# A change to a kernel

A Trainium2 kernel in raw Bass. Each change is traced through the code before it is run; then its result is given, and at the end why.

## The inputs

From the reference program:

~~~python
D_MODEL = 1024
BATCH = 1
SEQ = 256
DEPTH = 2
DEC_BATCH = 8
DEC_SEQ = 1
PAST_LEN = 2048
PAGE_SIZE = 128
N_EVEN = (DEPTH + 1) // 2
N_ODD = DEPTH // 2
MIX_WIDTH = D_MODEL
GLA_HEADS = 4
GLA_VALUE = MIX_WIDTH // 2
GLA_DV = GLA_VALUE // GLA_HEADS
GLA_DK = GLA_DV // 2
GLA_LOWRANK = 16
GATE_NORMALIZER = 16.0
GLA_CHUNK = 64
CONV_CH = MIX_WIDTH - GLA_VALUE
CONV_K = 3
IN0_WIDTHS = (GLA_HEADS * GLA_DK, GLA_HEADS * GLA_DK, GLA_VALUE, GLA_VALUE, GLA_LOWRANK,
              CONV_CH, CONV_CH, CONV_CH)
IN0_DIM = sum(IN0_WIDTHS)
S5_WIDTH = D_MODEL
S5_GROUP = 16
S5_GROUPS = S5_WIDTH // S5_GROUP
S5_STATE = 64
D_FF = 11 * 256
N_EXPERTS = 8
TOP_K = 2
D_FF_EXPERT = 7 * D_MODEL // 2
EPS = 1e-6
kernel_name = "hybrid_gla_shortconv_s5_moe_decode_step"
~~~

The reference program's inputs, by name, type and shape:

~~~text
x_prompt: float32 [1, 256, 1024]
x_sample: float32 [8, 1, 1024]
c_prompt: float32 [1, 1024]
c_sample: float32 [8, 1024]
state_gla: float32 [8, 1, 4, 64, 128]
state_conv: float32 [8, 1, 2, 512]
state_s5_re: float32 [8, 1, 64, 64]
state_s5_im: float32 [8, 1, 64, 64]
w_ada: float32 [2, 1024, 6144]
b_ada: float32 [2, 6144]
g_norm: float32 [2, 4, 1024]
w_in0: float32 [1, 1024, 3088]
w_gate_up: float32 [1, 16, 256]
b_gate_up: float32 [1, 256]
g_head_norm: float32 [1, 128]
w_conv: float32 [1, 3, 512]
w_out0: float32 [1, 1024, 1024]
w_ffn_gate: float32 [1, 1024, 2816]
w_ffn_up: float32 [1, 1024, 2816]
w_ffn_down: float32 [1, 2816, 1024]
w_in1: float32 [1, 1024, 1024]
s5_a_re: float32 [1, 64, 64]
s5_a_im: float32 [1, 64, 64]
s5_log_dt: float32 [1, 64]
s5_b_re: float32 [1, 64, 64, 16]
s5_b_im: float32 [1, 64, 64, 16]
s5_c_re: float32 [1, 64, 16, 64]
s5_c_im: float32 [1, 64, 16, 64]
s5_d: float32 [1, 64, 16]
w_glu: float32 [1, 1024, 2048]
w_router: float32 [1, 1024, 8]
w_exp_gate: float32 [1, 8, 1024, 3584]
w_exp_up: float32 [1, 8, 1024, 3584]
w_exp_down: float32 [1, 8, 3584, 1024]
~~~

## The kernel

This version passes the check below. Parts that the changes do not touch are left out, as marked.

~~~python
from contextlib import ExitStack
import numpy as np
import concourse.bass as bass
from concourse import mybir
ALU = mybir.AluOpType
ACT = mybir.ActivationFunctionType
AX = mybir.AxisListType
F32 = mybir.dt.float32
F32R = mybir.dt.float32r
I32 = mybir.dt.int32
P = 128
D = 1024
KT = D // P
# ... lines 14 to 21 left out
QUAD = 32
# ... lines 23 to 104 left out
def hybrid_trunk(nc, x_prompt, x_sample, c_prompt, c_sample, state_gla, state_conv, state_s5_re, state_s5_im,
# ... lines 106 to 109 left out
    with ExitStack() as ctx:
# ... lines 111 to 113 left out
        def sem(name):
            return ctx.enter_context(nc.semaphore(name))
        ring = [sb(f"ring{i}", [P, PIECE]) for i in range(RING)]
        with ExitStack() as plain:
            plain_hi, plain_lo = ([plain.enter_context(nc.sbuf_tensor(f"plain_{n}{i}", [P, HALF], F32)) for i in range(3)]
# ... lines 119 to 129 left out
        csT = sb("csT", [P, KT, QUAD])
# ... lines 131 to 134 left out
        ident = sb("ident", [P, P])
# ... lines 136 to 142 left out
        group_mask = sb("group_mask", [P, 2])
# ... lines 144 to 153 left out
        bank = [ctx.enter_context(nc.psum_tensor(f"bank{i}", [P, W], F32)) for i in range(8)]
# ... lines 155 to 168 left out
        def bview(ap, shape, *dims):
            for d in dims:
                ap = ap.unsqueeze(d)
            return ap.broadcast_to(shape)
# ... lines 173 to 207 left out
        b_steps = [view(5808 + 2048 * i, S5T, 4, 16) for i in range(2)]
        s_out_rows = view(5808, 4, P)
        s5_rows = view(7920, 16, P, rows=S5T)
        b_raw = view(9968, 2, W)
        c_now = view(9968, 2, S5T, 16)
        cols = view(10992, 8, S5T)
        steps_t = view(11248, CHUNKS)
        s_last = view(11312, 2, S5T)
        s_state = view(11376, 2, NS, S5T)
        s_in = view(11888, 2, NS, S5T)
        log_dt = view(12080, 4, rows=S5T)
        d_col = view(12400, S5T)
        not_first = view(12432, CHUNKS)
        hT_flat = hT[:, :, :].rearrange("p a b -> p (a b)")
        c_raw = shaped(hT_flat[:, 0:1024], (2, S5T, 16))
        s_rows = shaped(hT_flat[:, 1024:1536], (2, TP))
        s_tmp = shaped(hT_flat[:, 1536:2048], (2, NS, S5T))
        c_steps = [shaped(w[2][:, :], (S5T, 4, 16)) for w in (plain_hi, plain_lo)]
        turn_cos = shaped(fT_flat[:, 0:2048], (KT, 4, CHUNKS))
        turn_sin = shaped(sq_flat[:, 0:2048], (KT, 4, CHUNKS))
        pads, mats = plain_hi[0:2], plain_lo[0:2]
        turns, turn_tmp = (shaped(w[1][:, :], (S5T, CHUNKS)) for w in (plain_hi, plain_lo))
        b_pad = [shaped(x[:, 0:1024], (2, 4, P)) for x in pads]
        c_pad = [shaped(x[:, 1024:2048], (2, 4, P)) for x in pads]
# ... lines 232 to 237 stand in the diff
        zg_sig = view(6400, 4, T)
        x_tok = view(0, 3, D)
        def two(at, *shape):
            n = int(np.prod(shape))
            return [shaped(parts[:, at + n * i:at + n * i + n], shape) for i in range(2)]
        xg = two(0, KT, P)
        g_act = view(4096, 2, W)
        h_act = view(5120, 2, W)
        h_t = [two(2048 + 2 * W * i, W) for i in range(2)]
        y_job = view(7168, 2, W)
        pick = view(8192, 3, P)
        x_raw = view(8192, D)
        slots = view(9224, P)
        before = view(9352, P)
        logits_t = view(9480, T, rows=EXPERTS)
        lg = view(9744, 3, EXPERTS)
        sel = view(9768, 3, EXPERTS)
        ex = view(9792, 3, EXPERTS)
        comb = view(9816, 3, EXPERTS)
        slot_of = view(9840, 3, EXPERTS)
        valid = view(9864, 3)
        m_tok = view(9868, 3)
        d_tok = view(9872, 3)
        row_of = view(9876, 3, EXPERTS)
# ... lines 262 to 270 left out
        earlier = view(10344, EXPERTS, EXPERTS)
# ... lines 272 to 289 left out
        y_rows = nc.dram_tensor("y_rows", (P * (JOBS + 1), D), F32).ap()
        ring_loaded = [sem(f"ring_loaded{i}") for i in range(RING)]
        half_loaded = [sem(f"half_loaded{i}") for i in range(HALVES)]
        c_loaded, vec_loaded, x_loaded, small_loaded, s0_loaded, router_loaded = (
            sem(n) for n in ("c_loaded", "vec_loaded", "x_loaded", "small_loaded", "s0_loaded",
                             "router_loaded"))
        consts_ready, v_step, p_step, a_step, t_step = (
            sem(n) for n in ("consts_ready", "v_step", "p_step", "a_step", "t_step"))
        start_t, start_copied, cs_ready, cs_cleared = (
            sem(n) for n in ("start_t", "start_copied", "cs_ready", "cs_cleared"))
        acc_full, acc_free, row_t, mod_ready = (sem(n) for n in ("acc_full", "acc_free", "row_t", "mod_ready"))
        sq_ready, ms_ready, root_ready, scaled_ready, h_ready, x_ready, pre_ready = (
            sem(n) for n in ("sq_ready", "ms_ready", "root_ready", "scaled_ready", "h_ready", "x_ready", "pre_ready"))
        z_full, z_copied, gate_parts, b_ready, exps_ready, kd_ready, qk_ready = (
            sem(n) for n in ("z_full", "z_copied", "gate_parts", "b_ready", "exps_ready", "kd_ready", "qk_ready"))
        tok_full, tok_copied, att_full, att_masked, ds_full, s_ready = (
            sem(n) for n in ("tok_full", "tok_copied", "att_full", "att_masked", "ds_full", "s_ready"))
        spread_ready, kv_full, kv_added, mixed_o, mixed_y, conv_u = (
            sem(n) for n in ("spread_ready", "kv_full", "kv_added", "mixed_o", "mixed_y", "conv_u"))
        osq_ready, oms_ready, oroot_ready, q_split, o_sample_full = (
            sem(n) for n in ("osq_ready", "oms_ready", "oroot_ready", "q_split", "o_sample_full"))
        s5_loaded, c_raw_loaded, s5_rows_ready, exp_ready, trig_ready, s5_cols_t, s5_cols = (
            sem(n) for n in ("s5_loaded", "c_raw_loaded", "s5_rows_ready", "exp_ready", "trig_ready", "s5_cols_t",
                             "s5_cols"))
        steps_ready, c_now_ready, turns_ready, table_ready, table_saved, cos_loaded, sin_loaded, u_cleared, k_cleared, u_first, u_second = (
# ... lines 315 to 322 stand in the diff
                             "y_used", "y_moved"))
        last_copied, gelu_ready, s5_t, s5_out, glu_ready, s5_stored = (
            sem(n) for n in ("last_copied", "gelu_ready", "s5_t", "s5_out", "glu_ready", "s5_stored"))
        logits_full, logits_copied, lg_full, xt_full, xt_copied, moe_consts, lg_ready, sel_ready, pos_full, jobs_ready = (
            sem(n) for n in ("logits_full", "logits_copied", "lg_full", "xt_full", "xt_copied", "moe_consts",
                             "lg_ready", "sel_ready", "pos_full", "jobs_ready"))
        part_hi, part_lo = sem("part_hi"), sem("part_lo")
        over_ready = sem("over_ready")
        early_units_used, hi_ready, lo_ready = (sem(n) for n in ("early_units_used", "hi_ready", "lo_ready"))
        gath_full, xg_hi_ready, xg_lo_ready, gate_full, up_full, g_ready, h_act_ready, ht_full, ht_hi_ready, ht_lo_ready, down_done = (
            sem(n) for n in ("gath_full", "xg_hi_ready", "xg_lo_ready", "gate_full", "up_full", "g_ready", "h_act_ready",
                             "ht_full", "ht_hi_ready", "ht_lo_ready", "down_done"))
        y_ready, pick_ready, rows_ready, x_zeroed, x_scattered, x_raw_loaded, y_row_stored, y_last_stored = (
            sem(n) for n in ("y_ready", "pick_ready", "rows_ready", "x_zeroed", "x_scattered", "x_raw_loaded",
                             "y_row_stored", "y_last_stored"))
        y_gathered = [sem(f"y_gathered{b}") for b in range(3)]
        y_weighted, y_mixed, y_ms_ready, y_root_ready, out_ready = (
            sem(n) for n in ("y_weighted", "y_mixed", "y_ms_ready", "y_root_ready", "out_ready"))
        outs_t, outs_copied_act, outs_copied_dve, y_stored = (
            sem(n) for n in ("outs_t", "outs_copied_act", "outs_copied_dve", "y_stored"))
        hid_ready, out_done = sem("hid_ready"), sem("out_done")
        pieces, at = [], 0
        for _, k, n in PIECES:
            pieces.append((dense_rows[at:at + P * k * n].rearrange("(p k n) -> p k n", k=k, n=n), k, n))
            at += P * k * n
# ... lines 348 to 366 left out
        def place(ks, r, s):
            src = uT[QUAD * r:QUAD * r + QUAD, ks, 0:TP].rearrange("p k (c s) -> p k c s", s=4)[:, :, :, s]
            return u_in[QUAD * s:QUAD * s + QUAD, ks, r, NS:NS + CHUNKS], src
        def from_chunks(ks, r, s):
            to = hT[QUAD * r:QUAD * r + QUAD, ks, 0:TP].rearrange("p k (c s) -> p k c s", s=4)[:, :, :, s]
            return to, y_tok[QUAD * s:QUAD * s + QUAD, ks, r, :]
# ... lines 373 to 380 left out
        def split_dense_hi(act, n):
# ... lines 382 to 386 left out
            act.activation(hi, raw, ACT.Copy).then_inc(hi_ready, 1)
# ... lines 388 to 412 left out
        def split_hi(act, j, u):
            if u % 2 == 0:
                act.wait_ge(half_loaded[u // 2 % HALVES], loaded_count(j, u // 2))
            act.activation(hi_slots[u % AHEAD], raw_unit(u), ACT.Copy).then_inc(hi_ready, 1)
# ... lines 417 to 517 left out
        def _(pool):
            count = [0]
            def step(ins):
                count[0] += 1
                ins.then_inc(p_step, 1)
                pool.wait_ge(p_step, count[0])
            step(pool.memset(ident[:, :], 0.0))
            pool.affine_select(out=ident[:, :], in_=ident[:, :], compare_op=ALU.not_equal, fill=1.0, base=0,
# ... lines 526 to 528 left out
            for i in range(P // QUAD):
                step(pool.affine_select(out=fold[:, :], in_=fold[:, :], compare_op=ALU.not_equal, fill=1.0,
                                        base=-QUAD * i, pattern=[[-1, NC]], channel_multiplier=1))
# ... lines 532 to 564 left out
            def wc(j, n):
                return bview(vecB[:, 66 + 4 * j:70 + 4 * j], [P, 4, n], 2)
# ... lines 567 to 619 left out
            def pad_c(k):
                if k >= 2:
                    pool.wait_ge(y_full, k - 1)
                for i in range(2):
                    mask = (half_rows, minus_half_rows)[i]
                    ins = pool.tensor_tensor(c_pad[k % 2][:, i, :, :].rearrange("q r (s g o) -> q (r s) g o", g=2, o=16),
                                             bview(c_steps[i][:, 4 * k:4 * k + 4, :, :].rearrange("q r s o -> q (r s) o"),
                                                   [P, 16, 2, 16], 2),
                                             bview(mask[:, :], [P, 16, 2, 16], 1, 3), ALU.mult)
                ins.then_inc(c_pad_ready, 1)
# ... lines 630 to 638 left out
            for k in range(KT + 1):
                if k < KT:
                    wk = work[k % 2]
                    pool.tensor_tensor(decay[k % 2], bview(cols[:, 3, 4 * k:4 * k + 4], [P, 4, CHUNKS], 2),
                                       bview(not_first, [P, 4, CHUNKS], 1), ALU.mult)
# ... lines 644 to 711 left out
        def _(act):
# ... lines 713 to 715 left out
            def step(ins):
                count[0] += 1
                ins.then_inc(a_step, 1)
                act.wait_ge(a_step, count[0])
# ... lines 720 to 728 left out
            def evac(out, func=ACT.Copy, rows=P, n=T, **more):
# ... lines 730 to 754 left out
            def token_parts(ks):
                act.activation(h_parts[0][:, ks, :], hT[:, ks, :], ACT.Copy).then_inc(part_hi, 1)
# ... lines 757 to 768 left out
            def last_states(j):
                act.wait_ge(xre_ready, j + 1)
                act.wait_ge(xim_ready, j + 1)
                act.activation(s_last[:, :, j], xri[j % 3][:, :, TP - 1], ACT.Copy)
                act.activation(s_out[:, :, :, j], xri[j % 3][:, :, TP:T], ACT.Copy).then_inc(last_copied, 1)
# ... lines 774 to 839 left out
            act.activation(oT.rearrange("p (a g) t -> p a t g", g=2)[:, :, TP:T, :], o_samples, ACT.Copy)
# ... lines 841 to 891 left out
            ada(13)
            for t in range(KT):
                evac_f(t)
                if t == 3:
                    act.wait_ge(steps_ready, 1)
                    for i in range(2):
                        ins = act.activation(c_now[:, i, :, :], c_raw[:, i, :, :], ACT.Copy, scale=(1.0, -1.0)[i])
                    ins.then_inc(c_now_ready, 1)
                    act.wait_ge(turns_ready, 1)
                    act.activation(turn_tmp, turns, ACT.Sin, scale=TWO_PI).then_inc(table_ready, 1)
                    act.wait_ge(table_ready, 1)
                    step(act.activation(turns, turns, ACT.Abs))
                    act.activation(turns, turns, ACT.Sin, scale=-TWO_PI, bias=half_pi[:, :]).then_inc(table_ready, 1)
                if t == 5:
                    split_dense_hi(act, 38)
                    act.wait_ge(table_saved, 32)
                    split_dense_hi(act, 39)
            root()
            ada(14)
            squares_of_x(1)
            ada(15)
            root()
            affine(1, 0, 2)
            ada(16)
# ... lines 916 to 922 stand in the diff
                                             b_steps[i][:, 4 * k:4 * k + 4, :, :].rearrange("q r s i -> q (r s) i"),
                                             ACT.Copy, scale=half_rows[:, g:g + 1])
                ins.then_inc(b_pad_ready, 1)
            for t in range(KT):
                evac(uT[:, t, :])
                if t == 1:
                    split_dense_hi(act, 40)
                if t == 3:
                    split_dense_hi(act, 41)
                if t == 5:
                    act.wait_ge(acc_full, dense_halves[40][2])
                    pad_b(0)
            def b_mats(k):
                act.wait_ge(tr_full, k + 1)
# ... lines 937 to 942 stand in the diff
                if k >= 2:
                    act.wait_ge(y_full, k - 1)
                for to, at, n, step_ in ((0, 0, 4, 3), (0, 1, 1, 2), (1, 2, 1, 2), (2, 3, 1, 2), (0, 2, 2, 1), (0, 3, 1, 0)):
                    ins = act.activation(k_mat[k % 2][QUAD * to:QUAD * (to + n), :, step_, :],
                                         k_pad[k % 2][QUAD * at:QUAD * (at + n), :, :], ACT.Copy)
                ins.then_inc(k_mat_ready, 1)
            def sample_states(k):
                if k >= 2:
                    act.wait_ge(y_full, k - 1)
                for i in range(2):
                    ins = act.activation(x_in[k % 2][:, i, :, 0:NS],
                                         s_state[:, i, :, 4 * k:4 * k + 4].rearrange("q s r -> q r s"), ACT.Copy)
                ins.then_inc(xs_ready, 1)
            def last_states(k):
                act.wait_ge(xre_ready, k + 1)
                act.wait_ge(xim_ready, k + 1)
                act.activation(s_last[:, :, 4 * k:4 * k + 4], x_in[k % 2][:, :, :, NS + CHUNKS], ACT.Copy)\
                    .then_inc(last_copied, 1)
            def gelu(k):
                act.wait_ge(y_full, k + 1)
                out = bank[4][:, 0:4 * (NS + CHUNKS)].rearrange("q (r c) -> q r c", r=4)
# ... lines 964 to 974 stand in the diff
                    act.wait_ge(u_cleared, 1)
                    for s_ in range(4):
                        act.activation(*place(slice(4, 8), k + 1, s_), ACT.Copy)
                    for at, s_ in ((0, 0), (CHUNKS + NS, 3)):
                        ins = act.activation(u_in[QUAD * s_:QUAD * s_ + QUAD, 4:8, k + 1, at:at + NS],
                                             uT[QUAD * (k + 1):QUAD * (k + 1) + QUAD, 4:8, TP:T], ACT.Copy)
                    if k == 2:
                        ins.then_inc(u_second, 1)
                if k < KT:
                    sample_states(k)
                    k_mats(k)
                if k < 3:
                    ada(17 + k)
                if 1 <= k <= KT:
                    last_states(k - 1)
                if k >= 2:
                    gelu(k - 2)
                if k == KT:
                    ada(20)
                    split_dense_hi(act, 42)
            act.wait_ge(y_used, KT)
            for r in range(2):
                for s_ in range(4):
                    act.activation(*from_chunks(slice(4, 8), r, s_), ACT.Copy)
            act.activation(hT[0:QUAD, :, TP:T], y_one[0:QUAD, :, 0, :], ACT.Copy)
            act.activation(hT[QUAD:2 * QUAD, :, TP:T], y_one[0:QUAD, :, 1, :], ACT.Copy).then_inc(y_moved, 1)
            ada(21)
            act.wait_ge(c_pad_ready, KT)
# ... lines 1003 to 1007 left out
            for i in range(2):
                act.wait_ge(s5_t, i + 1)
                if i == 0:
                    act.activation(out_rows.rearrange("q a b -> q (a b)"), bank[7][0:S5T, 0:256], ACT.Copy)\
                        .then_inc(s5_out, 1)
                else:
                    act.activation(s_out_rows.rearrange("q a b -> q (a b)"), bank[4][:, :], ACT.Copy)\
# ... lines 1015 to 1032 left out
            act.activation(logits_t, bank[7][0:EXPERTS, 0:T], ACT.Copy).then_inc(logits_copied, 1)
            for n in range(6):
# ... lines 1035 to 1038 left out
                act.activation(x_tok[0:rows, n // 2, W * (n % 2):W * (n % 2) + W], bank[n % 4][0:rows, :], ACT.Copy)\
# ... lines 1040 to 1042 left out
            def xg_hi(j, half):
                act.wait_ge(gath_full, 2 * j + half + 1)
                act.activation(xg[0][:, 4 * half:4 * half + 4, :].rearrange("q a b -> q (a b)"),
                               bank[7 if half == 0 else 2][:, :], ACT.Copy).then_inc(xg_hi_ready, 1)
# ... lines 1047 to 1052 left out
            def job(j):
                def ht_hi(c):
                    act.wait_ge(ht_full, NCHK * j + c + 1)
                    act.activation(h_t[c % 2][0], bank[6][:, :], ACT.Copy).then_inc(ht_hi_ready, 1)
                for u in range(NU):
# ... lines 1058 to 1073 left out
                    if h == NH - 1:
                        act.wait_ge(y_row_stored, 16 * j + 16)
                        act.activation(y_job[:, 0, :], bank[4][:, :], ACT.Copy).then_inc(y_ready, 1)
            for_jobs(act, job)
            act.activation(act_table[:, :], half_pi[:, :], ACT.Sqrt)
            for i in range(0, 10, 2):
                act.wait_ge(outs_t, i + 1)
                to, rows = turned(i)
                act.activation(to, bank[TAIL_BANKS[i % 6]][0:rows, :], ACT.Copy).then_inc(outs_copied_act, 1)
            def weighted(b):
                rows = P if b < 2 else NS
                act.wait_ge(y_gathered[b], 32)
                act.activation(y_second[b][0:rows, :], y_second[b][0:rows, :], ACT.Copy,
# ... lines 1087 to 1102 left out
        def _(dve):
            count = [0]
            norms = [0]
            def step(ins):
                count[0] += 1
                ins.then_inc(v_step, 1)
                dve.wait_ge(v_step, count[0])
            def mod_rows(i):
# ... lines 1111 to 1114 left out
                dve.tensor_tensor(modT[l][:, 4 * j:4 * j + 4, :], rows, bview(b, [P, 4, NC], 2), ALU.add)\
                    .then_inc(mod_ready, 1)
            def coefs(l, part, which):
                g = [bview(vecB[:, (4 * l + 2 * part + j) * KT:(4 * l + 2 * part + j + 1) * KT], [P, KT, NC], 2)
# ... lines 1119 to 1130 left out
            wide_rstd = bview(rstd[:, TP:T], [P, KT, NS], 1)
# ... lines 1132 to 1208 left out
            for a in range(2):
                ins = dve.tensor_tensor(q_halves[:, a, :, :], bview(pT[:, Q + a, TP:T], [P, NS, 2], 2),
                                        bview(half_rows[:, :], [P, NS, 2], 1), ALU.mult)
# ... lines 1212 to 1225 left out
            for b in range(2):
                dve.wait_ge(att_full, b + 1)
                dve.tensor_tensor(attn[:, b, :].rearrange("p (h i) -> p h i", i=P),
                                  bank[6 + b][:, :].rearrange("p (h i) -> p h i", i=P),
                                  bview(attn_mask, [P, H, P], 1), ALU.mult).then_inc(att_masked, 1)
# ... lines 1231 to 1252 left out
            step(dve.tensor_tensor(s0, s0, bview(alpha, [P, NS, 2, P], 3), ALU.mult))
            def spread_values(h):
# ... lines 1255 to 1257 left out
                dve.tensor_tensor(spread_v[:, h % 2, :, :], bview(vs_tok[:, P * h:P * h + P], [NS, NS, P], 1),
                                  bview(ident[0:NS, 0:NS], [NS, NS, P], 2), ALU.mult).then_inc(spread_ready, 1)
# ... lines 1260 to 1306 left out
            def prepare(part):
                V = dve
                if part == 0:
                    V.wait_ge(exp_ready, 1)
                    dt = bview(log_dt[:, 2:4], [S5T, 2, 64], 2)
# ... lines 1312 to 1359 left out
            dve.tensor_reduce(group_mask[:, :], group_rows[:, :].rearrange("q (m g) -> q g m", g=2), AX.X, ALU.add)
            f = [bview(cols[:, 3 + i, :], [P, S5T, 16], 2) for i in range(2)]
# ... lines 1362 to 1369 left out
            by = [bview(cols[:, 1 + i, :], [P, S5T, 16], 2) for i in range(2)]
# ... lines 1371 to 1387 left out
            by_step = bview(steps_t, [P, S5T, CHUNKS], 1)
            def times_steps(out, n):
                return dve.tensor_tensor(out, by_step, bview(cols[:, n, :], [P, S5T, CHUNKS], 2), ALU.mult)
# ... lines 1391 to 1398 left out
            ab = [bview(cols[:, 1 + i, :], [P, NS, S5T], 1) for i in range(2)]
# ... lines 1400 to 1425 left out
            for half in range(2):
                dve.wait_ge(acc_free, TILES["in1"] + 4 * half + 4)
                ks = slice(4 * half, 4 * half + 4)
                for r in range(4 - 2 * half):
                    for s_ in range(4):
                        dve.tensor_copy(*place(ks, r, s_))
                    for at, s_ in ((0, 0), (CHUNKS + NS, 3)):
                        ins = dve.tensor_copy(u_in[QUAD * s_:QUAD * s_ + QUAD, ks, r, at:at + NS],
                                              uT[QUAD * r:QUAD * r + QUAD, ks, TP:T])
                ins.then_inc((u_first, u_second)[half], 1)
            mod_rows(16)
            def turn_back(k):
                wk, cos, sin = work[k % 2], turn_cos[:, k, :, :], turn_sin[:, k, :, :]
                re, im = (bank[1 + i][:, 0:4 * (CHUNKS + NS)].rearrange("q (r c) -> q r c", r=4) for i in range(2))
                dve.wait_ge(w_full, k + 1)
                if k == 0:
                    dve.wait_ge(cos_loaded, 16)
                    dve.wait_ge(sin_loaded, 16)
                if k >= 2:
                    dve.wait_ge(xre_ready, k - 1)
                    dve.wait_ge(xim_ready, k - 1)
                dve.tensor_tensor(wk[:, 0, :, :], cos, re[:, :, 0:CHUNKS], ALU.mult)
                dve.tensor_tensor(wk[:, 1, :, :], sin, im[:, :, 0:CHUNKS], ALU.mult)
                dve.tensor_tensor(wk[:, 2, :, :], cos, im[:, :, 0:CHUNKS], ALU.mult)
                dve.tensor_tensor(wk[:, 3, :, :], sin, re[:, :, 0:CHUNKS], ALU.mult)
                for i, x in enumerate((re, im)):
                    ins = dve.tensor_tensor(s_out[:, i, :, 4 * k:4 * k + 4].rearrange("q s r -> q r s"),
                                            s_in[:, i, :, 4 * k:4 * k + 4].rearrange("q s r -> q r s"),
                                            x[:, :, CHUNKS:CHUNKS + NS], ALU.add)
                ins.then_inc(w_used, 1)
            def lags(k):
# ... lines 1457 to 1465 stand in the diff
                                                   scalar=d_col[96:P, 4 * k + r:4 * k + r + 1], in1=last[:, r, :],
                                                   op0=ALU.mult, op1=ALU.add)
                ins.then_inc(k_pad_ready, 1)
            def scans(k):
                wk = work[k % 2]
                dve.wait_ge(w_ready, k + 1)
                for i in (0, 2):
                    flat = wk[:, i, :, :].rearrange("q r c -> q (r c)")
                    dve.tensor_tensor_scan(flat, decay[k % 2].rearrange("q r c -> q (r c)"), flat, 0.0, ALU.mult, ALU.add)\
                        .then_inc(z_ready, 1)
            def rotate_im(k):
                wk, x = work[k % 2], x_in[k % 2][:, 1, :, NS + 1:]
                dve.wait_ge(z_ready, 2 * k + 2)
                if k >= 2:
                    dve.wait_ge(y_full, k - 1)
                    dve.wait_ge(last_copied, k - 1)
                dve.tensor_tensor(x, turn_sin[:, k, :, :], wk[:, 0, :, :], ALU.mult)
                step(dve.tensor_tensor(wk[:, 3, :, :], turn_cos[:, k, :, :], wk[:, 2, :, :], ALU.mult))
                dve.tensor_tensor(x, x, wk[:, 3, :, :], ALU.add).then_inc(xim_ready, 1)
            lags(0)
# ... lines 1486 to 1496 stand in the diff
                    dve.wait_ge(y_used, 4)
                    for r in (2 * k - 14, 2 * k - 13):
                        for s_ in range(4):
                            dve.tensor_copy(*from_chunks(slice(0, 4), r, s_))
            split_dense_lo(dve, 42)
            dve.wait_ge(y_used, KT)
            for r in range(2, 4):
                for s_ in range(4):
                    dve.tensor_copy(*from_chunks(slice(4, 8), r, s_))
            for r in range(2, 4):
                ins = dve.tensor_copy(hT[QUAD * r:QUAD * r + QUAD, :, TP:T], y_one[0:QUAD, :, r, :])
            ins.then_inc(y_moved, 1)
            for k in range(KT):
                token_parts(PARTS_OF["glu"] + k, slice(k, k + 1))
            mod_rows(20)
            for n in (43, 44):
                split_dense_lo(dve, n)
            for t in range(KT):
                for n in {0: (45, 46, 47), 2: (48,), 4: (49,)}.get(t, ()):
                    split_dense_lo(dve, n)
                dve.wait_ge(acc_free, TILES["glu"] + 4 * (t // 4) + 4 + t + 1)
                dve.tensor_tensor(fT[:, t, :], fT[:, t, :], zg_sig[:, t % 4, :], ALU.mult).then_inc(glu_ready, 1)
                if t == 4:
                    mod_rows(21)
# ... lines 1521 to 1534 left out
            mine, other = bview(lg, [P, 3, EXPERTS, EXPERTS], 3), bview(lg, [P, 3, EXPERTS, EXPERTS], 2)
# ... lines 1536 to 1538 left out
            dve.tensor_tensor(ex, lg, bview(m_tok, [P, 3, EXPERTS], 2), ALU.subtract).then_inc(lg_ready, 1)
            step(dve.tensor_tensor(by_e(cmp_b), by_e(cmp_b), bview(earlier, [P, 3, EXPERTS, EXPERTS], 1), ALU.mult))
# ... lines 1541 to 1545 left out
            step(dve.tensor_tensor(sel, sel, bview(valid, [P, 3, EXPERTS], 2), ALU.mult))
# ... lines 1547 to 1550 left out
            step(dve.tensor_tensor(comb, comb, bview(d_tok, [P, 3, EXPERTS], 2), ALU.mult))
# ... lines 1552 to 1561 left out
            def rows_of_tokens():
# ... lines 1563 to 1569 left out
                step(dve.tensor_tensor(tmp24, tmp24, bview(lot_jump, [P, 3, EXPERTS], 1), ALU.mult))
                step(dve.tensor_tensor(row_of, slot_of, bview(first_row, [P, 3, EXPERTS], 1), ALU.add))
# ... lines 1572 to 1579 left out
                step(dve.tensor_tensor(tmp24, row_of, bview(row_first, [P, 3, EXPERTS], 2), ALU.is_equal))
# ... lines 1581 to 1652 left out
        def _(pe):
# ... lines 1654 to 1656 left out
            def mm(out, lhsT, rhs, start, stop):
                return pe.matmul(out, lhsT, rhs, start=start, stop=stop, skip_group_check=True)
            count = [0]
            def step(ins):
                count[0] += 1
                ins.then_inc(t_step, 1)
                pe.wait_ge(t_step, count[0])
# ... lines 1664 to 1674 left out
            def product(out, w, c, src, kts, first, last):
                for j, k in enumerate(kts):
                    ins = mm(out, w[:, j, c:c + P], src[:, k, :], first and j == 0, last and j == len(kts) - 1)
                return ins
            def ada_part(w, out, ks):
                for k in ks:
                    at = QUAD * (k % 4)
                    ins = mm(out[at:at + QUAD, :], csT[:, k, :], w[:, k, :], k < 4, k >= 4)
# ... lines 1683 to 1686 left out
            def ada_rows(i):
# ... lines 1688 to 1690 left out
                for q in range(4):
                    at = 36 * (i % 2) + NC * q
                    ins = mm(row_bank[:, at:at + NC], modrow[:, P * q:P * q + P], fold[:, :], True, True)
                ins.then_inc(row_t, 1)
            def mean_square(ks=range(KT)):
                for k in ks:
                    pe.wait_ge(sq_ready, KT * norms[0] + k + 1)
                    ins = mm(ms_bank[:, 0:T], mean_d[:, :], sq[:, k, :], k == 0, k == KT - 1)
# ... lines 1699 to 1701 left out
            def dense(tiles, product=None, squares=False, first=0):
                for t in range(first, first + tiles):
# ... lines 1704 to 1710 left out
                    for at, k in enumerate(ks):
# ... lines 1712 to 1715 left out
                        for a, b in ((0, 0), (1, 0), (0, 1)):
                            ins = mm(out, w[b][:, k, c:c + P], h_parts[a][:, k, :], at == a == b == 0,
# ... lines 1718 to 1725 left out
            for k in range(KT):
                ins = pe.transpose(bank[4][:, NC * k:NC * k + NC], crow[:, P * k:P * k + P], ident[0:NC, 0:NC])
# ... lines 1728 to 1730 left out
            for k in range(KT):
# ... lines 1732 to 1734 left out
                for b in range(2):
                    pe.transpose(out[:, P * b:P * b + P], xrow[:, b, P * k:P * k + P], ident[:, :])
                pe.transpose(out[:, TP:T], xrow[0:NS, 2, P * k:P * k + P], ident[0:NS, 0:NS]).then_inc(start_t, 1)
            ada(0)
            pe.wait_ge(vec_loaded, 16 * 6)
            pe.transpose(bank[7][:, 96:192], rawA, ident[0:96, 0:96])
            pe.transpose(bank[7][:, 192:271], rawB, ident[0:79, 0:79])
            for k in range(4):
                ins = pe.transpose(bank[7][:, 288 + 16 * k:304 + 16 * k], conv_rows[:, P * k:P * k + P],
                                   ident[0:16, 0:16])
# ... lines 1745 to 1757 left out
            for k in range(KT):
                pe.wait_ge(h_ready, k + 1)
                ins = mm(out[0:LOWRANK, 0:T], glr_w[:, k, :], hT[:, k, :], k == 0, k == KT - 1)
# ... lines 1761 to 1764 left out
            for a in range(2):
                mm(bank[6 + a][:, 0:T], gate_up_w[:, P * a:P * a + P], pT[0:LOWRANK, GLR, :], True, True)\
# ... lines 1767 to 1777 left out
            for b in range(2):
                for h in range(H):
                    ins = pe.transpose(bank[6 + b][:, P * h:P * h + P], pT[:, V + h, P * b:P * b + P], ident[:, :])
                ins.then_inc(tok_full, 1)
            for h in range(H):
                ins = pe.transpose(bank[4][0:NS, P * h:P * h + P], pT[:, V + h, TP:T], ident[:, :])
# ... lines 1784 to 1788 left out
            for a in range(2):
                ins = pe.transpose(bank[6][0:NS, P * a:P * a + P], pT[:, K_ + a, TP:T], ident[:, :])
# ... lines 1791 to 1793 left out
            for b in range(2):
                for a in range(2):
                    at = TP * b + P * a
                    ins = pe.transpose(bank[7][:, at:at + P], e_dec[:, a, P * b:P * b + P], ident[:, :])
# ... lines 1798 to 1802 left out
            for b in range(2):
                pe.wait_ge(tok_copied, 4 + b)
                for h in (0, 2, 1, 3):
                    rows, a = slice(64 * (h % 2), 64 * (h % 2) + 64), h // 2
                    cols_ = slice(P * b, P * b + P)
                    ins = mm(bank[6 + b][:, P * h:P * h + P], pT[rows, K_ + a, cols_], pT[rows, Q + a, cols_], True, True)
# ... lines 1809 to 1814 left out
            for c in range(NCH):
# ... lines 1816 to 1822 left out
                for a in range(2):
                    ins = mm(bank[(4, 6, 7, 4)[c]][:, 256 * a:256 * a + 256], kd_tok[rows, b, P * a:P * a + P],
                             v_tok[rows, b, 256 * a:256 * a + 256], True, True)
                ins.then_inc(ds_full, 1)
            def kv(n):
# ... lines 1828 to 1833 left out
                for g in range(2):
                    ins = mm(bank[(6, 7, 4, 6)[n]][64 * g:64 * g + 64, :], ks_tok[:, P * a + 64 * g:P * a + 64 * g + 64],
# ... lines 1836 to 1850 left out
            for a in range(2):
                for i in range(NS):
                    at = 2 * (NS * a + i)
                    ins = mm(bank[4][:, at:at + 2], s0[:, i, a, :], q_halves[:, a, i, :], True, True)
            ins.then_inc(o_sample_full, 1)
            ada_rows(8)
            def head_mean_square(h):
# ... lines 1858 to 1860 left out
                mm(bank[(6, 7, 4, 6)[h]][:, 0:T], ones[:, :], sq_flat[:, T * h:T * h + T], True, True).then_inc(oms_ready, 1)
            for h in range(H):
# ... lines 1863 to 1867 left out
                for b in range(2):
                    mm(out[:, P * b:P * b + P], v_tok[:, b, P * h:P * h + P], attn[:, b, P * h:P * h + P], b == 0, False)
                for c in range(1, NCH):
                    ins = mm(out[:, CH * c:CH * c + CH], s_chunk[rows, c - 1, a, :], pT[rows, Q + a, CH * c:CH * c + CH],
# ... lines 1872 to 1883 left out
            for group in GROUPS:
# ... lines 1885 to 1888 left out
                if 16 in group:
                    pe.wait_ge(s5_rows_ready, 3)
                    pe.wait_ge(c_raw_loaded, 64)
                    for i, name in enumerate(("mag", "abre", "abim", "fre", "fim", "turns", "hi", "lo")):
                        ins = pe.transpose(bank[7][:, S5T * i:S5T * i + S5T], s5_rows[:, ROWS.index(name), :],
                                           ident[0:S5T, 0:S5T])
                    ins.then_inc(s5_cols_t, 1)
                    for i in range(2):
                        for h in range(2):
                            at = 256 * i + P * h
                            ins = pe.transpose(bank[4][:, at:at + P], s_rows[:, i, P * h:P * h + P], ident[:, :])
# ... lines 1900 to 1908 left out
                    for j, out in enumerate(outs):
                        ins = product(out, w, P * j, hid, kts, half == 0, half == 1)
                        if half == 1:
                            ins.then_inc(acc_full, 1)
                if i == 0:
                    ada_rows(13)
                if i:
                    mean_square([2 * i - 2, 2 * i - 1])
            mean_square([KT - 2, KT - 1])
            ada(14)
            ada_rows(14)
            ada(15)
            mean_square()
            ada_rows(15)
            ada(16)
            dense(2, "in1")
            ada_rows(16)
            dense(KT - 2, first=2)
            def turns_of_b(k):
                pe.wait_ge(b_pad_ready, k + 1)
                if k:
                    pe.wait_ge(b_mat_ready, k)
                for i in range(2):
                    for r in range(4):
                        ins = pe.transpose(bank[6 + i][:, P * r:P * r + P], b_pad[k % 2][:, i, r, :], ident[:, :])
                ins.then_inc(tr_full, 1)
# ... lines 1935 to 1945 stand in the diff
                if k:
                    pe.wait_ge(w_used, k)
                n = CHUNKS + NS
                for i in range(2):
                    for r in range(4):
                        ins = mm(bank[1 + i][:, n * r:n * r + n], b_mat[k % 2][:, i, r, :], u_in[:, k, r, NS:], True, True)
                ins.then_inc(w_full, 1)
            def outputs(k):
                for ready in (c_pad_ready, k_mat_ready, xs_ready, xre_ready, xim_ready):
                    pe.wait_ge(ready, k + 1)
                if k:
                    pe.wait_ge(y_used, k)
                n = CHUNKS + NS
                for r in range(4):
                    out = bank[4][:, n * r:n * r + n]
                    mm(out, k_mat[k % 2][:, r, :, :].rearrange("q s m -> q (s m)"), u_in[:, k, r, 0:n], True, False)
                    for i in range(2):
                        ins = mm(out, c_pad[k % 2][:, i, r, :], x_in[k % 2][:, i, r, 0:n], False, i == 1)
                ins.then_inc(y_full, 1)
            pe.wait_ge(c_now_ready, 1)
            pe.wait_ge(acc_free, TILES["in1"] + KT)
# ... lines 1967 to 1980 stand in the diff
                    ada(17 + k)
                if k == KT:
                    ada(20)
            ada_rows(20)
            ada(21)
            pe.wait_ge(last_copied, KT)
            for i in range(2):
                ins = pe.transpose(bank[7][0:S5T, P * i:P * i + P], s_last[:, i, :], ident[:, :])
            ins.then_inc(s5_t, 1)
            pe.wait_ge(w_used, KT)
            pe.wait_ge(y_used, KT)
            flat = s_out.rearrange("q i s t -> q i (s t)")
            for i in range(2):
                for h in range(2):
                    ins = pe.transpose(bank[4][:, 256 * i + P * h:256 * i + P * h + P], flat[:, i, P * h:P * h + P],
                                       ident[:, :])
            ins.then_inc(s5_t, 1)
            dense(2, "glu")
            ada_rows(21)
            dense(10, first=2)
            mean_square(range(4))
            dense(4)
            mean_square(range(4, KT))
            ada(22)
# ... lines 2005 to 2010 left out
            for k in range(KT):
                pe.wait_ge(h_ready, 3 * KT + k + 1)
                ins = mm(bank[7][0:EXPERTS, 0:T], router_w[:, k, :], hT[:, k, :], k == 0, k == KT - 1)
            ins.then_inc(logits_full, 1)
            def token_rows(src, n, full, at):
                b, cols_ = n // 2, slice(P * (n // 2), min(P * (n // 2) + P, T))
                rows = cols_.stop - cols_.start
                for q in range(4):
                    ins = pe.transpose(bank[at][0:rows, P * q:P * q + P], src[:, 4 * (n % 2) + q, cols_], ident[:, :])
# ... lines 2020 to 2023 left out
            for b in range(3):
                rows = P if b < 2 else NS
                ins = pe.transpose(bank[7][0:rows, EXPERTS * b:EXPERTS * b + EXPERTS],
                                   logits_t[:, P * b:P * b + rows], ident[0:EXPERTS, 0:EXPERTS])
# ... lines 2028 to 2032 left out
            for b in range(3):
                out = bank[7][:, EXPERTS * b:EXPERTS * b + EXPERTS]
                for a in range(b + 1):
                    mm(out, (before if a == b else ones[:, :]), sel[:, a, :], a == 0, a == b)
            for a in range(3):
                ins = mm(bank[7][:, 24:32], ones[:, :], sel[:, a, :], a == 0, a == 2)
            ins.then_inc(pos_full, 1)
            def gather_first():
                pe.wait_ge(pick_ready, 1)
                for half in range(2):
                    out = bank[7 if half == 0 else 2]
                    for q in range(4):
                        for b in range(3):
                            ins = mm(out[:, P * q:P * q + P], x_tok[:, b, P * (4 * half + q):P * (4 * half + q) + P],
                                     pick[:, b, :], b == 0, b == 2)
                    ins.then_inc(gath_full, 1)
            def turn_x(j):
                pe.wait_ge(x_raw_loaded, 16 * j)
                for half in range(2):
                    out = bank[7 if half == 0 else 2]
                    for q in range(4):
                        at = P * (4 * half + q)
                        ins = pe.transpose(out[:, P * q:P * q + P], x_raw[:, at:at + P], ident[:, :])
                    ins.then_inc(gath_full, 1)
            def job(j):
                def hidden(kind, c, full):
                    out = bank[2 * (c % 2) + (kind == "up")]
                    for q in range(4):
# ... lines 2061 to 2063 left out
                        for k in range(2):
                            for a, b in ((0, 0), (1, 0), (0, 1)):
                                ins = mm(out[:, :], xg[a][:, 2 * q + k, :], w[b][:, k, :], q == k == a == b == 0,
                                         q == 3 and k == 1 and b == 1)
                        ins.then_inc(full if q == 3 else early_units_used, 1)
                def turn_h(c):
# ... lines 2070 to 2072 left out
                    for q in range(4):
                        ins = pe.transpose(bank[6][:, P * q:P * q + P], h_act[:, c % 2, P * q:P * q + P], ident[:, :])
                    ins.then_inc(ht_full, 1)
                def down(c, halves=(0, 1)):
                    pe.wait_ge(ht_lo_ready, NCHK * j + c + 1)
                    for q in (q for h in halves for q in (2 * h, 2 * h + 1)):
# ... lines 2079 to 2081 left out
                        for a, b in ((0, 0), (1, 0), (0, 1)):
                            for half in range(2):
                                ins = mm(bank[4 + half][:, :], h_t[c % 2][a][:, P * q:P * q + P],
# ... lines 2085 to 2108 left out
            for i in range(10):
# ... lines 2110 to 2112 left out
                for q in range(4):
                    k, at = 4 * (i % 2) + q, slice(P * q, P * q + P)
                    if i < 4:
                        ins = pe.transpose(out[:, at], xT[:, k, P * (i // 2):P * (i // 2) + P], ident[:, :])
                    elif i < 6:
                        ins = mm(out[:, at], coefG[3][:, k, 0:1].broadcast_to([P, P]), ident[:, :], True, True)
                    elif i < 8:
                        ins = pe.transpose(out[0:NS, at], xT[:, k, TP:T], ident[:, :])
                    else:
                        ins = pe.transpose(out[0:NS, at], coefG[3][:, k, 1:NC], ident[:, :])
# ... lines 2123 to 2129 left out
def states_laid_out(inputs):
# ... lines 2131 to 2138 left out
    out["s5_d"] = inputs["s5_d"][0].reshape(S5T, 2, 16).transpose(1, 2, 0).reshape(QUAD, S5T)
# ... lines 2140 to 2184 left out
~~~

## The check

Each version is built for the chip and then run in the instruction-level simulator with its race detector on. The run must end, and the outputs must be finite and agree with the reference within bounds. A version can fail by a data race, a semaphore race, a deadlock, NaN or inf, wrong values, a read of memory that it has not written, or a refusal by the build. The simulator fills memory that was never written with NaN and refuses most reads of bytes that still belong to an earlier tile.

## Change 1, to the kernel above

~~~diff
--- before.py
+++ after.py
@@ -232,6 +232,7 @@
         b_mat = [shaped(x[:, 0:1024], (2, 4, P)) for x in mats]
         k_mat = [shaped(x[:, 1024:1536], (4, 4, QUAD)) for x in mats]
         k_pad = [shaped(x[:, 1536:1664], (4, QUAD)) for x in mats]
+        lag_rows = [x[:, 1664:1792] for x in mats]
         work = [shaped(plain_parts[:, 1024 * i:1024 * i + 1024], (4, 4, CHUNKS)) for i in range(2)]
         x_in = [shaped(plain_parts[:, 2048 + 584 * i:2632 + 584 * i], (2, 4, CHUNKS + NS + 1)) for i in range(2)]
         decay = [shaped(plain_parts[:, 3216 + 256 * i:3472 + 256 * i], (4, CHUNKS)) for i in range(2)]
@@ -315,8 +316,8 @@
             sem(n) for n in ("steps_ready", "c_now_ready", "turns_ready", "table_ready", "table_saved",
                              "cos_loaded", "sin_loaded", "u_cleared", "k_cleared",
                              "u_first", "u_second"))
-        b_pad_ready, c_pad_ready, tr_full, b_mat_ready, k_full, k_pad_ready, k_mat_ready = (
-            sem(n) for n in ("b_pad_ready", "c_pad_ready", "tr_full", "b_mat_ready", "k_full", "k_pad_ready",
+        b_pad_ready, c_pad_ready, tr_full, b_mat_ready, lag_full, lag_copied, k_full, k_pad_ready, k_mat_ready = (
+            sem(n) for n in ("b_pad_ready", "c_pad_ready", "tr_full", "b_mat_ready", "lag_full", "lag_copied", "k_full", "k_pad_ready",
                              "k_mat_ready"))
         w_full, w_used, w_ready, z_ready, xre_ready, xim_ready, xs_ready, y_full, y_used, y_moved = (
             sem(n) for n in ("w_full", "w_used", "w_ready", "z_ready", "xre_ready", "xim_ready", "xs_ready", "y_full",
@@ -916,7 +917,7 @@
             def pad_b(k):
                 if k >= 2:
                     act.wait_ge(tr_full, k - 1)
-                    act.wait_ge(k_full, k - 1)
+                    act.wait_ge(lag_full, k - 1)
                 for i in range(2):
                     for g in range(2):
                         ins = act.activation(b_pad[k % 2][:, i, :, :].rearrange("q r (s g i) -> q (r s) g i", g=2, i=16)[:, :, g, :],
@@ -937,6 +938,11 @@
                 for i in range(2):
                     ins = act.activation(b_mat[k % 2][:, i, :, :].rearrange("q r p -> q (r p)"), bank[6 + i][:, :], ACT.Copy)
                 ins.then_inc(b_mat_ready, 1)
+            def copy_lags(k):
+                act.wait_ge(lag_full, k + 1)
+                if k >= 2:
+                    act.wait_ge(k_full, k - 1)
+                act.activation(lag_rows[k % 2], bank[3][:, 0:P], ACT.Copy).then_inc(lag_copied, 1)
             def k_mats(k):
                 act.wait_ge(k_pad_ready, k + 1)
                 act.wait_ge(k_cleared, 1)
@@ -964,11 +970,13 @@
                 act.activation(y_tok[:, k, :, :], out[:, :, NS:NS + CHUNKS], ACT.Gelu_apprx_tanh)
                 act.activation(y_one[:, k, :, :], out[:, :, 0:NS], ACT.Gelu_apprx_tanh).then_inc(y_used, 1)
             b_mats(0)
+            copy_lags(0)
             act.wait_ge(acc_full, TILES["in1"] + KT)
             pad_b(1)
             for k in range(KT + 2):
                 if k + 1 < KT:
                     b_mats(k + 1)
+                    copy_lags(k + 1)
                 if k + 2 < KT:
                     pad_b(k + 2)
                 if k in (1, 2):
@@ -1457,9 +1465,12 @@
                 dve.wait_ge(k_full, k + 1)
                 if k >= 2:
                     dve.wait_ge(k_mat_ready, k - 1)
-                step(dve.tensor_tensor(k_pad[k % 2].rearrange("q r (g o) -> q r g o", g=2),
-                                       bview(bank[3][:, 0:64].rearrange("q (r o) -> q r o", r=4), [P, 4, 2, 16], 2),
-                                       bview(group_mask[:, :], [P, 4, 2, 16], 1, 3), ALU.mult))
+                for pair in range(2):
+                    of_pair = bank[3][:, P + 64 * pair:P + 64 * pair + 64].rearrange("q (x o) -> q x o", o=16)[:, 0:4:3, :]
+                    ins = dve.tensor_tensor(k_pad[k % 2][:, 2 * pair:2 * pair + 2, :].rearrange("q r (g o) -> q r g o", g=2),
+                                            bview(of_pair, [P, 2, 2, 16], 2),
+                                            bview(group_mask[:, :], [P, 2, 2, 16], 1, 3), ALU.mult)
+                step(ins)
                 last = k_pad[k % 2][96:P, :, :]
                 for r in range(4):
                     ins = dve.scalar_tensor_tensor(out=last[:, r, :], in0=ident[96:P, 96:P],
@@ -1486,11 +1497,11 @@
             for k in range(KT + 1):
                 if k < KT:
                     turn_back(k)
-                if k + 1 < KT:
-                    lags(k + 1)
                 if k:
                     scans(k - 1)
                     rotate_im(k - 1)
+                if k + 1 < KT:
+                    lags(k + 1)
                 if 1 <= k <= 3:
                     mod_rows(16 + k)
                 if k >= KT - 1:
@@ -1935,11 +1946,14 @@
             def lag_products(k):
                 if k:
                     pe.wait_ge(k_pad_ready, k)
-                for r in range(4):
-                    for i in range(2):
-                        ins = mm(bank[3][:, 16 * r:16 * r + 16], b_pad[k % 2][:, i, r, :], c_now[:, i, 4 * k + r, :],
-                                 i == 0, i == 1)
-                ins.then_inc(k_full, 1)
+                for i in range(2):
+                    for r in range(4):
+                        pair = c_now[:, i, 4 * k + r // 2 * 2:4 * k + r // 2 * 2 + 2, :].rearrange("q t o -> q (t o)")
+                        ins = mm(bank[3][QUAD * r:QUAD * r + QUAD, 0:P], pair, b_pad[k % 2][:, i, r, :], i == 0, i == 1)
+                ins.then_inc(lag_full, 1)
+            def turn_lags(k):
+                pe.wait_ge(lag_copied, k + 1)
+                pe.transpose(bank[3][:, P:2 * P], lag_rows[k % 2], ident[:, :]).then_inc(k_full, 1)
             def chunk_sums(k):
                 pe.wait_ge(b_mat_ready, k + 1)
                 pe.wait_ge(*((u_first, 1) if k < 4 else (u_second, 2)))
@@ -1967,14 +1981,16 @@
             turns_of_b(0)
             lag_products(0)
             chunk_sums(0)
+            turn_lags(0)
             for k in range(KT + 2):
                 if k + 1 < KT:
                     turns_of_b(k + 1)
+                    lag_products(k + 1)
                 if k >= 2:
                     outputs(k - 2)
                 if k + 1 < KT:
-                    lag_products(k + 1)
                     chunk_sums(k + 1)
+                    turn_lags(k + 1)
                 if 1 <= k <= 3:
                     ada_rows(16 + k)
                 if k < 3:
~~~

### Trace

1. The hunks, in order.
   - `lag_rows` is new: columns 1664:1792 of `plain_lo[0]` and `plain_lo[1]`.
   - Semaphores `lag_full` and `lag_copied` are new.
   - `pad_b` waits on `lag_full` instead of `k_full`.
   - ACT gains `copy_lags`: `bank[3][:, 0:P]` to `lag_rows[k % 2]`. It is called after `b_mats(0)` and after each `b_mats(k + 1)`.
   - DVE `lags` reads `bank[3]` columns 128:256 in two pairs, and `lags(k + 1)` moves behind `scans` and `rotate_im`.
   - PE `lag_products` swaps operands and writes four 32-partition strips. `turn_lags` transposes into `bank[3][:, P:2 * P]`. `lag_products(k + 1)` moves ahead of `outputs(k - 2)`, and `turn_lags(k + 1)` follows `chunk_sums(k + 1)`.

2. Does `lag_rows` overlap a neighbour? Within one `mats` tensor, `b_mat` takes 0:1024, `k_mat` 1024:1536, `k_pad` 1536:1664 and `lag_rows` 1664:1792. `c_pad` reaches column 2048 in the partner tensors, made with the same `HALF`, so the new range is inside. `turn_tmp` covers all 2048 columns of `plain_lo[1]`, but ACT passes `wait_ge(table_saved, 32)` at t == 5, long before any copy. The clear behind `k_cleared` is left out; nothing printed extends it past `k_mat`.

3. Can a dense half still occupy those columns? `copy_lags(0)` waits for `lag_full` 1, issued by PE after every in1 matmul, and the Trainium skill page on TensorE states that matmuls complete in program order. `copy_lags(1)` comes later still, and also after `acc_full >= TILES["in1"] + KT`. At the end, DVE writes half 42 only after its `lags(7)` saw `k_full` 8, so all transposes have read `lag_rows`. This reuse is ordered.

4. Is the product the same? The old form was out[m, 16r+o] = sum over q of b_pad[q, m] times c_now[q, r, o]. The new stationary operand is [128, 32], tiles `r // 2 * 2` and the next; the moving operand is [128, 128]. Row 32r + 16t + o holds tile (r//2*2 + t). The needed t is r % 2, giving rows 0, 48, 64 and 112 for r = 0, 1, 2, 3. After the transpose these are columns. In `lags`, pair 0 starts at 128 and `0:4:3` picks blocks 0 and 3, offsets 0 and 48. Pair 1 adds 64, giving 64 and 112. All four match.

5. Are the views legal? `of_pair` is [P, 2, 16], with `unsqueeze(2)` [P, 2, 1, 16], broadcast to [P, 2, 2, 16]. The mask becomes [P, 1, 2, 1]. The output is two rows of `k_pad` as [P, 2, 2, 16]. DVE has one PSUM tensor input, the mask being in SBUF. The merge `q t o -> q (t o)` is 32 contiguous elements. Outputs start at partitions 0, 32, 64, 96, as in `ada_part`. The fp32 transpose output fits one bank: columns to 256 of 512.

6. Does the order i outer, r inner break accumulation? Four groups are open together in bank 3. The skill page on PSUM says a starting matmul clears written-bits over the bank times the quadrants it writes. Each r owns one quadrant, so r = 1 starting leaves r = 0 intact. The i = 1 matmul then adds in its own quadrant. The later transpose clears bits, but the sums are finished and only bits, not data, are cleared.

7. Who touches bank 3 at the same time?
   - ACT reads after `lag_full` k+1; PE next writes bank 3 in `turn_lags(k)`, behind `lag_copied >= k + 1`. In between PE writes banks 6 and 7, 4, or 1 and 2.
   - DVE reads after `k_full` k+1; PE next writes in `lag_products(k + 1)`, behind `k_pad_ready >= k + 1`.
   - ACT's copy of k+1 needs `lag_full` k+2, which is behind that same wait, so ACT and DVE do not meet.
   
   The old code already rewrote bank 3 in this loop. The `row_bank` definition is left out; nothing printed puts it in bank 3.

8. Are the double buffers protected? `copy_lags(k)` for k >= 2 waits `k_full >= k - 1`, the end of `turn_lags(k - 2)`. `pad_b(k)` waits `tr_full` and `lag_full` at k - 1, covering both readers of `b_pad[k % 2]`; `turn_lags` no longer reads `b_pad`. `k_pad[k % 2]` stays behind `k_mat_ready >= k - 1`. Of the two DVE writes to `k_pad`, only the second is stepped. The skill calls the DVE queue strict FIFO, and the self-wait on the later instruction follows the earlier one.

9. Does the start run without a cycle? PE issues `turns_of_b(0)`, `lag_products(0)`, `chunk_sums(0)`, then `turn_lags(0)` needs `lag_copied` 1. ACT gives it after `b_mats(0)`, with no wait on PE's later work. `k_full` 1 releases `lags(0)`, hence `k_pad_ready` 1. At k = 0 PE needs `b_pad_ready` 2 from `pad_b(1)`, `k_pad_ready` 1, `w_used` 1 from `turn_back(0)`, and `lag_copied` 2 from ACT's first trip. All are reachable.

10. At k = 2: `lag_products(3)` needs `k_pad_ready` 3, from DVE `lags(2)` at its trip 1, now after `rotate_im(0)`. That trip needs `w_ready` 1 from Pool and `k_full` 3 from PE's trip 1. `outputs(0)` needs `xim_ready` 1, already given. `chunk_sums(3)` needs `w_used` 3, from `turn_back(2)` at the head of DVE's trip 2. ACT `copy_lags(3)` needs `lag_full` 4, now before `outputs(0)`, so ACT's later waits on `y_full` 1 are met. DVE `lags(3)` needs `k_mat_ready` 2, from ACT's trip 1.

11. In general, `lags(k)` sits behind `rotate_im(k - 2)`, which wants `y_full` k - 3 and `last_copied` k - 3, both from earlier trips. At k = 6, `lag_products(7)` wants `k_pad_ready` 7 from DVE trip 5, and `turn_lags(7)` wants `lag_copied` 8 from the head of ACT trip 6. At k = 7 and 8 no lag calls remain; DVE's `wait_ge(y_used, 4)` is met by `gelu(3)` in ACT trip 5. Pool's loop is partly left out, but its partners `w_used` and `z_ready` still come in the same order, and `scans` now comes earlier. No cycle appears.

12. Two more semaphores add to a visible list that stays under the 256 on the core, of which some are reserved. Every increment of `lag_full` and `lag_copied` comes from one engine, in order.

13. The riskiest new access is the shared use of bank 3 by ACT, DVE and PE. It closes with `pe.wait_ge(lag_copied, k + 1)` and `pe.wait_ge(k_pad_ready, k)`. Values, layout and waits all agree, so the forecast is a pass, with residual doubt on the omitted clear and Pool lines.

Verdict before the run: it passes the check (chance of passing: 87 in 100).

### Result

The version passed the check. It also gave the right result on a Trainium2 chip.

## Why change 1 passed

A near version failed with a data race:

~~~text
PsumBankConflict: PSUM bank conflict (core 0): DVE READ(bank3) and the earlier PE WRITE(bank3) both use PSUM bank 3, partitions 0-31, and nothing orders them: the earlier instruction is PE instruction #2616 and engine DVE is only synchronized with PE instructions through #2603.
Prior Instruction I-9348 :  PE Matmult out=[dt.float32@bank3_set:[[512, 32], [1, 128]]] in=[dt.float32@plain_hi1_set+512:[[2048, 128], [1, 128]], dt.float32@arena_set+10544:[[12608, 128], [1, 32]]] start_tensor_calc=False stop_tensor_calc=True tile_size=(128, 32) tile_position=(0, 0) 
[cut]
~~~

From that version to this one:

~~~diff
--- before.py
+++ after.py
@@ -1946,15 +1946,12 @@
             def lag_products(k):
                 if k:
-                    pe.wait_ge(lag_copied, k)
+                    pe.wait_ge(k_pad_ready, k)
                 for i in range(2):
                     for r in range(4):
                         pair = c_now[:, i, 4 * k + r // 2 * 2:4 * k + r // 2 * 2 + 2, :].rearrange("q t o -> q (t o)")
-                        ins = pe.matmul(bank[3][QUAD * r:QUAD * r + QUAD, 0:P], pair, b_pad[k % 2][:, i, r, :],
-                                        start=i == 0, stop=i == 1, tile_position=(0, QUAD * r), skip_group_check=True)
+                        ins = mm(bank[3][QUAD * r:QUAD * r + QUAD, 0:P], pair, b_pad[k % 2][:, i, r, :], i == 0, i == 1)
                 ins.then_inc(lag_full, 1)
             def turn_lags(k):
                 pe.wait_ge(lag_copied, k + 1)
-                if k:
-                    pe.wait_ge(k_pad_ready, k)
                 pe.transpose(bank[3][:, P:2 * P], lag_rows[k % 2], ident[:, :]).then_inc(k_full, 1)
             def chunk_sums(k):
~~~

The easiest place to break was PSUM bank 3. After the change, PE writes products to columns 0:128, ACT copies them, PE writes the transpose to columns 128:256, and DVE reads that half. The columns are disjoint, but the Trainium skill's PSUM page says a collision goes by bank and 32-partition quadrant. PE's next `lag_products` must therefore wait for DVE's read as well as ACT's copy.

The context line `pe.wait_ge(k_pad_ready, k)` in `lag_products` does this. `k_pad_ready` k comes from the last instruction of `lags(k - 1)`, behind its two bank reads, of which the second is stepped. That read follows `k_full`, which follows `lag_copied`, so the one wait covers both readers.

The near version had `pe.wait_ge(lag_copied, k)` there and the `k_pad_ready` wait only in `turn_lags`. Its message names a PE matmult on bank 3, partitions 0-31, 128 columns. The operands `plain_hi1_set+512` and `arena_set+10544` are `b_pad[1]` with i = 1, r = 0 and `c_now` at tile 4, so this is `lag_products(1)`. From #2616 back to #2603 are 13 PE instructions: five matmuls of `lag_products(1)` and the eight transposes of `turns_of_b(1)`. So #2603 is the transpose of `turn_lags(0)`, which gives `k_full` 1, and the DVE read is that of `lags(0)`; nothing held `lag_products(1)` back until it was done. The same step also replaced an explicit `tile_position` with `mm`; the message does not concern that.

The trace in hindsight. The forecast was right. Step 7 decided it, by putting PE's next bank 3 write behind `k_pad_ready >= k + 1`. One detail there is false: "In between PE writes banks 6 and 7, 4, or 1 and 2". Between `lag_products` and `turn_lags` PE writes only bank 4 and banks 1 and 2; `turns_of_b` comes before `lag_products`. Step 8 says `turn_lags` "no longer reads `b_pad`"; it is a new function and never read it. The index sums of step 4 and the trip counts of steps 9 to 11 recount correctly. Steps 2, 7 and 11 left open the clear behind `k_cleared`, the place of `row_bank` and Pool's loop; the pass settles these for this version.

To carry over. When a change adds a second stage and a second reader in one PSUM bank, check that the next PE write to that bank waits for the last reader on every engine, even where the columns are disjoint.
